# A change to a kernel

A Trainium2 kernel in raw Bass. Each change is traced through the code before it is run; then its result is given, and at the end why.

## The inputs

From the reference program:

~~~python
D_MODEL = 1024
BATCH = 1
SEQ = 512
DEPTH = 1
D_RNN = D_MODEL
RNN_BLOCKS = 16
RNN_BLOCK_W = D_RNN // RNN_BLOCKS
CONV_W = 4
LRU_C = 8.0
HEAD_DIM = 64
N_Q_HEADS = D_MODEL // HEAD_DIM
N_KV_HEADS = 4
GQA_GROUP = N_Q_HEADS // N_KV_HEADS
WINDOW = 128
ATTN_BLOCK = WINDOW
ROPE_THETA = 10000.0
Q_W = N_Q_HEADS * HEAD_DIM
KV_W = N_KV_HEADS * HEAD_DIM
D_FF = 4 * D_MODEL
PLE_DIM = 256
NORM_EPS = 1e-6
IN_WIDTHS = [D_RNN, D_RNN, Q_W, KV_W, KV_W, D_MODEL, D_MODEL]
IN_TOTAL = int(sum(IN_WIDTHS))
SPLIT_IDX = [int(v) for v in np.cumsum(IN_WIDTHS)[:-1]]
DEPTH_2 = 2
ROPE_THETA_2 = 500000.0
MAX_POS_OFFSET = 4096
A_HEAD_DIM = 64
A_HEADS = D_MODEL // (2 * A_HEAD_DIM)
A_ROT = A_HEAD_DIM // 4
A_PATTERNS = ((128, 1), (512, 4), (2048, 16))
B_HEADS = D_MODEL // 128
B_Q_LORA = 3 * D_MODEL // 8
B_KV_LORA = D_MODEL // 4
B_NOPE = 64
B_ROPE = 32
B_V = 64
C_HEAD_DIM = 64
C_HEADS = D_MODEL // (2 * C_HEAD_DIM)
C_ROT = C_HEAD_DIM // 4
CONV_WIDTH = 3
Q_BLOCK = 128
def setup_inputs(seed=0):
    out = dict(first_inputs(seed))
    for name, value in second_inputs(seed + 1).items():
        if name != "x":
            out[name + "_2"] = value
    return out
def setup_inputs(seed=0):
    import zlib
    import numpy as np
    out = dict(_drawn_inputs(seed))
    spreads = {}
    factors = {'g_mix': 8.0,
     'conv_b': 3.671,
     'b_rg': 8.0,
     'b_ig': 8.0,
     'q_gain': 8.0,
     'k_gain': 8.0,
     'sinks': 25.058,
     'g_mlp': 3.841,
     'g_ple': 64.0,
     'ab_q_norm_2': 44.296,
     'ab_w_q_up_2': 4.503,
     'ab_kv_norm_2': 64.0,
     'c_subln_2': 26.367,
     'ffn_conv_b_2': 8.0}
    for name, (base, spread) in spreads.items():
        noise = np.random.default_rng([zlib.crc32(name.encode()), seed]).standard_normal(out[name].shape)
        drawn = base * np.exp(spread * noise) if base else spread * noise
        out[name] = __import__('jax').numpy.asarray(drawn.astype(out[name].dtype))
    for name, factor in factors.items():
        out[name] = (out[name] * factor).astype(out[name].dtype)
    return out
~~~

## The kernel

This version passes the check below. Parts that the changes do not touch are left out, as marked.

~~~python
import math
from collections import deque
from contextlib import ExitStack
import numpy as np
import concourse.bass as bass
from concourse import mybir
ALU = mybir.AluOpType
ACT = mybir.ActivationFunctionType
AX = mybir.AxisListType
F32 = mybir.dt.float32
F32R = mybir.dt.float32r
I32 = mybir.dt.int32
P = 128
S = 512
D = 1024
KT = D // P
HD = 64
# ... lines 18 to 22 left out
Q_LORA, KV_LORA = 3 * D // 8, D // 4
QL, KVL = Q_LORA // P, KV_LORA // P
B_HEADS, B_NOPE, B_ROPE, B_V = D // 128, 64, 32, 64
B_DIM = B_NOPE + B_ROPE
C_HEADS = 8
ALPHA = 4 ** 0.25
RMS_EPS, LN_EPS = 1e-6, 1e-5
LRU_C = 8.0
# ... lines 31 to 37 stand in the diff
            ("q_gain", 1), ("k_gain", 1), ("g_mlp", KT), ("g_ple", KT), ("q_norm", QL), ("kv_norm", KVL),
            ("subln", 1), ("ln_mix_g", 2 * KT), ("ln_mix_b", 2 * KT), ("ln_ffn_g", 2 * KT),
            ("ln_ffn_b", 2 * KT), ("ffn_conv_w", 2 * 3 * FT2), ("ffn_conv_b", 2 * FT2),
            ("freq_ac", 1), ("sign_ac", 1), ("freq_b", 1), ("sign_b", 1)]
# ... lines 42 to 46 left out
class Engine:
    def __init__(self, engine, sem):
        self.engine, self.sem, self.count, self.waited, self.last = engine, sem, 0, {}, None
    def wait(self, *tokens):
        for t in tokens:
            if t is None:
                continue
            if isinstance(t, list):
                self.wait(*t)
                continue
            sem, value = t
            key = sem.name
            if self.waited.get(key, 0) < value:
                self.waited[key] = value
                self.engine.wait_ge(sem, value)
    def push(self, fn, after=()):
        self.wait(*after)
        self.last = fn(self.engine)
    def mark(self):
        self.count += 1
        self.last.then_inc(self.sem, 1)
        return (self.sem, self.count)
    def step(self, fn, after=()):
        self.push(fn, after)
        return self.mark()
class Loads:
    def __init__(self, sem):
        self.sem, self.count = sem, 0
    def load(self, eng, out, in_, after=()):
        self.count += 16
        eng.push(lambda e: e.dma_start(out, in_), after)
        eng.last.then_inc(self.sem, 16)
        return (self.sem, self.count)
class Buf:
    def __init__(self, ap):
        self.ap, self.ready, self.free, self.open, self.used = ap, [], [], False, 0
class Pair:
    def __init__(self, hi, lo):
        self.hi, self.lo, self.ready, self.free = hi, lo, [], []
def f32(ap):
    return ap.bitcast(F32)
def program(nc, ctx, dram, n_chunks):
    sb = lambda name, shape, dt=F32: ctx.enter_context(nc.sbuf_tensor(name, shape, dt))
    sem = lambda name: ctx.enter_context(nc.semaphore(name))
    pe, act = Engine(nc.tensor, sem("pe_done")), Engine(nc.scalar, sem("act_done"))
    dve, pool = Engine(nc.vector, sem("dve_done")), Engine(nc.gpsimd, sem("pool_done"))
# ... lines 93 to 96 left out
    x_sb = sb("x_resid", [P, KT, S])
    a_hi, a_lo = sb("a_hi", [P, KT, S], F32R), sb("a_lo", [P, KT, S], F32R)
    h_hi, h_lo = sb("h_hi", [P, KT, S], F32R), sb("h_lo", [P, KT, S], F32R)
    m_sb = sb("m_tiles", [P, KT, S])
    t_sb = sb("t_tiles", [P, 8, S])
    qk_hi, qk_lo = sb("qk_hi", [P, 4, S], F32R), sb("qk_lo", [P, 4, S], F32R)
    v_hi, v_lo = sb("v_hi", [P, 2, 4, P], F32R), sb("v_lo", [P, 2, 4, P], F32R)
    pt_hi, pt_lo = sb("pt_hi", [P, 2, S], F32R), sb("pt_lo", [P, 2, S], F32R)
# ... lines 105 to 110 stand in the diff
    small = sb("small", [P, 128])
    psum = [ctx.enter_context(nc.psum_tensor(f"bank{i}", [P, S], F32)) for i in range(8)]
    ACC = 2
    bank = [Buf(b[:, :]) for b in psum]
    x = [Buf(x_sb[:, k, :]) for k in range(KT)]
    a = [Pair(a_hi[:, k, :], a_lo[:, k, :]) for k in range(KT)]
    h = [Pair(h_hi[:, k, :], h_lo[:, k, :]) for k in range(KT)]
    m = [Buf(m_sb[:, k, :]) for k in range(KT)]
    t = [Buf(t_sb[:, k, :]) for k in range(8)]
    qk = [Pair(qk_hi[:, k, :], qk_lo[:, k, :]) for k in range(4)]
# ... lines 121 to 126 stand in the diff
    ld = {}
    def load(name, out, in_, after=(), queue=sp):
        if name not in ld:
# ... lines 130 to 137 left out
    slot_hi = [w_hi[:, s, :] for s in range(SPLIT_SLOTS)]
# ... lines 139 to 143 left out
    idle_slots = deque([*range(SPLIT_SLOTS), EXTRA_B])
    retired = {EXTRA_A}
    slot_of, chunk_loaded, chunk_split = {}, {}, {}
# ... lines 147 to 151 left out
    def split_chunk(c):
        r, s = c % RAW_SLOTS, idle_slots.popleft()
        slot_of[c] = s
        free = [slot_used[s], chunk_loaded[c]]
        if stream["round_on_dve"]:
            rounded = dve.step(lambda e: e.tensor_copy(slot_hi[s], raw[:, r, :]), free)
        else:
            rounded = act.step(lambda e: e.activation(slot_hi[s], raw[:, r, :], ACT.Copy), free)
        rest = pool.step(lambda e: e.tensor_tensor(slot_lo[s], raw[:, r, :], f32(slot_hi[s]), ALU.subtract),
                         free + [rounded])
        chunk_split[c] = [rounded, rest]
        raw_read[r] = [rounded, rest]
        load_chunk(c + RAW_SLOTS)
    for c in range(RAW_SLOTS):
        load_chunk(c)
    got_mats = load("mats", mats[:, :, :], dram["mats"])
    def retire_slots(*slots):
        retired.update(slots)
        for s in slots:
            if s in idle_slots:
                idle_slots.remove(s)
    def return_slots(*slots):
# ... lines 174 to 186 stand in the diff
    def product(out, lhs_hi, lhs_lo, rhs_hi, rhs_lo, start, stop):
        pe.push(lambda e: e.matmul(out, lhs_hi, rhs_hi, start=start, stop=False))
        pe.push(lambda e: e.matmul(out, lhs_hi, rhs_lo, start=False, stop=False))
        pe.push(lambda e: e.matmul(out, lhs_lo, rhs_hi, start=False, stop=stop))
    put_off = []
    def later(tiles, steps):
        put_off.append([tiles, steps])
    def flush():
        while put_off:
            put_off.pop(0)[1]()
    def products(jobs, operand, kts=None):
        kts = list(range(len(operand))) if kts is None else kts
        for _, _, b in jobs:
            assert not b.open
            b.open = True
        for i, kt in enumerate(kts):
            for name, nt, b in jobs:
                hi, lo, ends = weight(name, kt, nt)
                if i == 0:
                    pe.wait(*b.free)
                pe.wait(*operand[i].ready)
                product(b.ap, hi, lo, operand[i].hi, operand[i].lo, i == 0, i == len(kts) - 1)
                if ends is not None:
                    slot_used[ends] = [pe.mark()]
                    if ends not in retired:
                        idle_slots.append(ends)
                last = i == len(kts) - 1
                if last:
                    done = (pe.sem, pe.count) if ends is not None else pe.mark()
                    b.ready, b.open = [done], False
                    use_count[0] += 1
                    b.used = use_count[0]
                if not last or b is not jobs[-1][2]:
                    due = [p for p in put_off if p[0] <= 1]
                    for p in put_off:
                        p[0] -= 1
                    for p in due:
                        put_off.remove(p)
                        p[1]()
                    yield
        for o in operand:
            o.free = [done]
        return done
    def linear(name, nt, operand, b, kts=None):
        return products([(name, nt, b)], operand, kts)
# ... lines 232 to 235 left out
        for i, (_, _, b) in enumerate(group):
# ... lines 237 to 254 left out
    def ring(name, things):
        ring_at[name] = ring_at.get(name, -1) + 1
        return things[ring_at[name] % len(things)]
    def acc(first, last):
        b = min((b for b in bank[first:last] if not b.open), key=lambda b: b.used)
        use_count[0] += 1
        b.used = use_count[0]
        return b
    wait_vec = [got_vec]
    def split(src, ready, dst, lo_engine, hi_engine=None, rows=slice(0, P)):
        hi_engine = hi_engine or act
        free = list(dst.free)
        if hi_engine is act:
            r = act.step(lambda e: e.activation(dst.hi[rows], src[rows], ACT.Copy), [ready, free])
        else:
            r = dve.step(lambda e: e.tensor_copy(dst.hi[rows], src[rows]), [ready, free])
        q = lo_engine.step(lambda e: e.tensor_tensor(dst.lo[rows], src[rows], f32(dst.hi[rows]), ALU.subtract),
                           [ready, free, r])
# ... lines 273 to 286 stand in the diff
    small_ready = [pool.step(lambda e: e.memset(small[:, 0:1], RMS_EPS)),
                   pool.step(lambda e: e.memset(small[:, 1:2], LN_EPS))]
    class Moments:
        def __init__(self, parts):
            self.parts, self.k = parts, 0
        def add(self, src, ready):
            i = self.k % len(self.parts)
            eng, acc = (dve, pool)[i], self.parts[i]
            if self.k < len(self.parts):
                if eng is dve:
                    done = dve.step(lambda e: e.tensor_copy(acc.ap, src), [ready, acc.ready, acc.free])
                else:
                    done = act.step(lambda e: e.activation(acc.ap, src, ACT.Copy), [ready, acc.ready, acc.free])
            else:
                done = eng.step(lambda e: e.tensor_tensor(acc.ap, acc.ap, src, ALU.add), [ready, acc.ready])
            acc.ready, acc.free = [done], []
            self.k += 1
            return done
        def add_square(self, src, ready, tmp):
            i = self.k % len(self.parts)
            if self.k < len(self.parts):
                acc = self.parts[i]
                sq = act.step(lambda e: e.activation(acc.ap, src, ACT.Square), [ready, acc.ready, acc.free])
                acc.ready, acc.free = [sq], []
                self.k += 1
                return sq
            sq = act.step(lambda e: e.activation(tmp.ap, src, ACT.Square), [ready, tmp.ready, tmp.free])
# ... lines 314 to 328 stand in the diff
            tmp = ring("norm_t", t[0:2])
            g = dve.step(lambda e: e.tensor_scalar(tmp.ap, x[k].ap, col(gain, k), None, ALU.mult),
# ... lines 331 to 377 stand in the diff
    sm = lambda i: small[:, 8 + KT * i:8 + KT * (i + 1)]
    lam_abs, lam_e, lam_s, lam_s2, lam_acc, c_lru = (sm(i) for i in range(6))
    w = dve.step(lambda e: e.tensor_scalar(lam_abs, lam, -1.0, None, ALU.mult), [wait_vec])
    w = dve.step(lambda e: e.tensor_tensor(lam_abs, lam_abs, lam, ALU.max), [w])
    w = act.step(lambda e: e.activation(lam_e, lam_abs, ACT.Exp, scale=-1.0), [w])
    w = dve.step(lambda e: e.tensor_scalar(lam_s, lam_e, 2.0, None, ALU.add), [w])
    w = dve.step(lambda e: e.reciprocal(lam_s, lam_s), [w])
# ... lines 385 to 394 left out
    def recurrent_branch():
# ... lines 396 to 398 left out
        def convolve(n, b, done):
            xr, xc = roles(n)["xr"], roles(n)["xc"]
            e1 = dve.step(lambda e: e.tensor_tensor(xr.ap, b.ap, rstd.ap, ALU.mult), [done, rstd.ready, xr.ready, xr.free])
            b.free = [e1]
            e2 = act.step(lambda e: e.activation(xc.ap, xr.ap, ACT.Identity, bias=col("conv_b", n),
                                                 scale=col("conv_w", 3 * KT + n)), [e1, xc.ready, xc.free, wait_vec])
            for d in (1, 2, 3):
                e2 = dve.step(lambda e: e.scalar_tensor_tensor(
# ... lines 407 to 418 left out
        def recur(n):
# ... lines 420 to 423 left out
            e2 = act.step(lambda e: e.activation(th.ap, r.ap, ACT.Tanh, scale=c_col), [th.ready, th.free])
            wv = r
            e3 = dve.step(lambda e: e.tensor_tensor(wv.ap, av.ap, av.ap, ALU.mult), [e1, e2])
            e3 = dve.step(lambda e: e.scalar_tensor_tensor(wv.ap, wv.ap, 1.0, th.ap, ALU.add, ALU.mult), [e2, e3])
# ... lines 428 to 439 left out
        for n in range(KT + 1):
# ... lines 441 to 446 left out
            if n < KT:
# ... lines 448 to 450 left out
                e1 = dve.step(lambda e: e.tensor_tensor(gl.ap, b.ap, rstd.ap, ALU.mult), [done, gl.ready, gl.free])
# ... lines 452 to 454 left out
        dst.ready = [load(f"rope{i}", dst.ap, dram["rope1"][i])]
# ... lines 456 to 459 left out
    band_ready = act.step(lambda e: e.activation(band_r, t[7].ap[:, 0:2 * P], ACT.Copy), [got_band])
    t[7].free = [band_ready]
    ident_ready = act.step(lambda e: e.activation(ident_r[:, :], ident, ACT.Copy), [got_mats])
    sinks = small[:, 64:64 + N_Q]
    got_sinks = load("sinks", sinks, dram["sinks"])
    neg_sinks_ready = dve.step(lambda e: e.tensor_scalar(sinks, sinks, -1.0, None, ALU.mult), [got_sinks])
    q_gain8 = small[:, 2:3]
    got_gain = dve.step(lambda e: e.tensor_scalar(q_gain8, col("q_gain"), HD ** -0.5, None, ALU.mult), [wait_vec])
# ... lines 468 to 474 stand in the diff
        b.free = [d]
        src.free = [swapped, c]
        cos_t.free, sin_t.free = [c], [d]
        r = dve.step(lambda e: e.tensor_tensor(s1.ap, s1.ap, s0.ap, ALU.add), [c, d])
# ... lines 479 to 485 stand in the diff
        done = pe.mark()
        src.free.append(done)
        seen = b.ap.rearrange("p (t d) -> p t d", t=4)
        prev = [done]
        for k, cols in parts:
            at = slice(k * HD, (k + 1) * HD)
            r = act.step(lambda e: e.activation(vv[k].hi[:, :, at], seen[:, :, cols], ACT.Copy), [prev, vv[k].free, zeros_v])
# ... lines 493 to 496 left out
        b.free = prev
    stats_sb = sb("stats_sb", [P, 48])
    stat_at = [0]
    def stat_cols():
        at = stat_at[0]
# ... lines 502 to 516 stand in the diff
            s.ready, s.free = [e1], []
            if kind == "v":
                continue
# ... lines 520 to 534 stand in the diff
        width = P if n == 0 else 2 * P
        rows = slice(par * HD, (par + 1) * HD)
        cols = slice(n * P, (n + 1) * P)
        keys = slice((n + 1) * P - width, (n + 1) * P)
        for jj in range(2):
            b = ring("scores", bank[3:5])
            view = b.ap.rearrange("p (h c) -> p h c", h=2)[:, :, 0:width]
            pe.wait(b.free, key.ready, band_ready, ident_ready)
            for u in range(2):
                q = h[4 * g + 2 * jj + u]
                pe.wait(*q.ready)
# ... lines 546 to 559 left out
            e2 = dve.step(lambda e: e.tensor_tensor(nm, nm, neg_sink, ALU.min), [e1, neg_sinks_ready])
            e3 = dve.step(lambda e: e.tensor_tensor(es, nm, neg_sink, ALU.subtract), [e2])
# ... lines 562 to 566 left out
            e3 = act.step(lambda e: e.activation(es, es, ACT.Exp), [e3])
            e4 = dve.step(lambda e: e.tensor_tensor(z, z, es, ALU.add), [ex, e3])
            e4 = dve.step(lambda e: e.reciprocal(z, z), [e4])
            p_t.ready = [dve.step(lambda e: e.tensor_scalar(pview[:, u, :], pview[:, u, :], z[:, u:u + 1], None, ALU.mult), [e4, ex])
                         for u in range(2)]
            p_t.free = []
            yield
    def window_values(g, n, par):
# ... lines 575 to 581 stand in the diff
                pe.push(lambda e: e.transpose(b.ap[:, j * P:(j + 1) * P], pv, ident))
            done = pe.mark()
            for p_t in probs:
                p_t.free = [done]
            dst = ring("pt", pt)
            b.free = split(b.ap, done, dst, dve)
            yield
            if par == 0 and cb == 0:
                pe.wait(*o.free)
            tt = n + cb - (width - 1)
            pe.wait(dst.ready, vv[par].ready)
# ... lines 593 to 597 left out
        if par == 1:
            oview = o.ap.rearrange("p (j q) -> p j q", j=4)
            cols = slice(n * P, (n + 1) * P)
# ... lines 601 to 607 left out
    def window_attention(g):
        units = [(n, par) for n in range(4) for par in range(2)]
        for i in range(len(units) + 1):
# ... lines 611 to 615 left out
            while going:
                going = False
                for s in (soft, vals):
                    if next(s, "end") != "end":
                        going = True
                        yield
    window_out = [[], []]
# ... lines 623 to 629 stand in the diff
            m[n].ready, m[n].free = [e1], []
            yield
    both_halves = [(0, slice(0, HD)), (1, slice(HD, P))]
    weave((qkv_first(0), 6 * KT))
    flush()
    weave((qkv_first(1), 6 * KT), (window_attention(0), WINDOW_STEPS))
    flush()
# ... lines 637 to 641 left out
    def gated_attention(n, b, done):
        e1 = dve.step(lambda e: e.tensor_tensor(m[n].ap, m[n].ap, b.ap, ALU.mult), [done, m[n].ready])
        b.free = [e1]
# ... lines 645 to 651 left out
    def gate_a(n, b, done):
        e1 = dve.step(lambda e: e.tensor_tensor(t[n].ap, b.ap, rstd.ap, ALU.mult), [done, t[n].ready, t[n].free])
        b.free = [e1]
        e1 = act.step(lambda e: e.activation(t[n].ap, t[n].ap, ACT.Sigmoid), [e1])
        t[n].ready, t[n].free = [e1], []
    def merge(n, b, done):
        e2 = dve.step(lambda e: e.tensor_tensor(t[n].ap, t[n].ap, b.ap, ALU.mult), [done, t[n].ready])
        b.free = [e2]
        e3 = dve.step(lambda e: e.tensor_tensor(m[n].ap, m[n].ap, t[n].ap, ALU.add), [e2, m[n].ready])
        t[n].ready, t[n].free = [e3], []
# ... lines 662 to 671 stand in the diff
        c1, c2 = 6.28125, float(round((2 * math.pi - 6.28125) * 2 ** 21) / 2 ** 21)
        c3 = 2 * math.pi - c1 - c2
        edge = float(np.nextafter(np.float32(math.pi), np.float32(0)))
# ... lines 675 to 677 left out
        pos.ready, pos.free = [w], []
# ... lines 679 to 689 left out
        n_.ready, n_.free = [w], []
# ... lines 691 to 693 left out
        ang.ready, ang.free = [c], []
        cos_t.ready, sin_t.ready = [c], [s]
        cos_t.free, sin_t.free = [], []
    def load_p(rows):
        for k in range(PLE_KT):
            got = load("p", m[7].ap, rows[k * P:(k + 1) * P, :], [m[7].free, m[7].ready])
            m[7].ready, m[7].free = [got], split(m[7].ap, got, qk[k], pool)
    def squared_relu(j, b, done):
        s = ring("ffn", t[0:4])
        e1 = dve.step(lambda e: e.scalar_tensor_tensor(s.ap, b.ap, 0.0, rstd.ap, ALU.max, ALU.mult),
                      [done, s.ready, s.free, rstd.ready])
        b.free = [e1]
# ... lines 706 to 712 stand in the diff
        def add_down(n, b, done, last=grp == N_GRP - 1):
# ... lines 714 to 719 stand in the diff
    def project_p(layer, n_from, n_to):
        for n in range(n_from, n_to):
            c = acc(0, 6)
            done = yield from linear(f"w_ple_proj{layer}", n, qk[0:2], c)
            e = act.step(lambda e: e.activation(m[n].ap, c.ap, ACT.Copy), [done, m[n].ready, m[n].free])
# ... lines 725 to 727 left out
    def embed(layer, src, dst, scaled):
        def gate(n, b, done):
            g = ring("ple", t[0:2])
            if scaled:
                e1 = dve.step(lambda e: e.tensor_tensor(g.ap, b.ap, rstd.ap, ALU.mult), [done, g.ready, g.free, rstd.ready])
# ... lines 733 to 737 left out
            e2 = dve.step(lambda e: e.tensor_tensor(g.ap, m[n].ap, g.ap, ALU.mult), [m[n].ready, e1])
            m[n].free = [e2]
            e3 = dve.step(lambda e: e.tensor_tensor(x[n].ap, x[n].ap, g.ap, ALU.add), [e2, x[n].ready, x[n].free])
# ... lines 741 to 758 left out
        mt.ready, mt.free = [q], [r]
        mask_ready += [r, q]
    def softmax_map(q, k, rows, probs, mask=False, combine=None):
        waiting = None
        for qt in range(4):
            b = ring("scores", bank[ACC:5])
            pe.wait(b.free, q.ready, k.ready)
            cols = slice(qt * P, (qt + 1) * P)
            product(b.ap, q.hi[rows, cols], q.lo[rows, cols], k.hi[rows], k.lo[rows], True, not mask)
            if mask:
                pe.wait(mask_ready)
# ... lines 770 to 777 left out
            e2 = act.step(lambda e: e.activation(p_t.ap, b.ap, ACT.Exp, bias=nm, accum_out=z), [e1, p_t.ready, p_t.free])
            b.free = [e2]
            p_t.ready, p_t.free = [e2], []
            def normalise(z=z, p_t=p_t, first=probs[qt], e2=e2):
                e3 = dve.step(lambda e: e.reciprocal(z, z), [e2])
# ... lines 783 to 785 left out
                else:
                    e3 = dve.step(lambda e: e.tensor_tensor(z, z, combine[0], ALU.mult), [e3, combine[1]])
# ... lines 788 to 790 left out
            if waiting is not None:
                waiting()
            waiting = normalise
            if qt < 3:
                yield
        waiting()
        yield
    def times_values(probs, v, o, first, last):
# ... lines 799 to 805 stand in the diff
                done = pe.mark()
                for p_t in probs:
                    p_t.free = [done]
                dst = ring("pt", pt)
                b.free = split(b.ap, done, dst, dve)
            if pending is not None:
                c, src = pending
                if c == 0 and first:
                    pe.wait(*o.free)
                pe.wait(src.ready, v.ready)
# ... lines 816 to 822 left out
        o.free = split(o.ap, o.ready, dst, dve)
    def qkv_of(prefix, n, dst, values, s0, s1):
        banks = {}
        if n == 0:
            banks = {"q": acc(3, 5), "k": acc(3, 5)}
            yield from products([(prefix + kind, n, b) for kind, b in banks.items()], a if prefix == "ab_" else h)
        for kind in ("q", "k", "v"):
# ... lines 830 to 845 left out
    def mixture_softmax(i):
        pair, rows = (i // 2) % 2, slice((i % 2) * HD, (i % 2 + 1) * HD)
# ... lines 848 to 862 left out
    def gain_latent(mom, i, gain, at):
        sq = mom.add_square(m[i].ap, m[i].ready, m[6])
        g = dve.step(lambda e: e.tensor_scalar(m[i].ap, m[i].ap, col(gain, at), None, ALU.mult), [m[i].ready, sq, wait_vec])
        m[i].ready, m[i].free = [g], []
    def half_of(steps, n):
        for _ in range(n):
# ... lines 869 to 877 left out
        scratch.ready, scratch.free = [r], []
        cos_t.free, sin_t.free = [d], [c]
        return r
    kpe, kpe_raw, rstd_kv = a[QL + KVL], m[QL + KVL], m[7]
    def norm_latents():
        r = rotate_rows(kpe_raw, m[6])
        for i in range(QL):
            m[i].free = split(m[i].ap, m[i].ready, a[i], pool if i % 2 else dve)
        kv_mom = Moments([rstd_kv])
        for i in range(QL, QL + KVL):
            gain_latent(kv_mom, i, "kv_norm", i - QL)
# ... lines 889 to 900 stand in the diff
        s = m[0]
        done = yield from linear("ab_q_up", hh, a[0:QL], b)
        e1 = dve.step(lambda e: e.tensor_tensor(s.ap, b.ap, rstd.ap, ALU.mult), [done, s.ready, s.free, rstd.ready])
        b.free = [e1]
        s.ready = [e1]
        r = rotate_rows(s, m[1])
        s.ready, s.free = [r], split(s.ap, r, q_dst, pool, rows=slice(0, B_DIM))
# ... lines 908 to 910 left out
        done = yield from linear("ab_kv_up", hh, a[QL:QL + KVL], b2)
        e1 = dve.step(lambda e: e.tensor_tensor(s2.ap, b2.ap, rstd_kv.ap, ALU.mult), [done, s2.ready, s2.free, rstd_kv.ready])
        rstd_kv.free = [e1]
        b2.free = [e1]
        k_free = list(k_dst.free)
        s2.ready, s2.free = [e1], split(s2.ap, e1, k_dst, pool, rows=slice(0, B_NOPE))
# ... lines 917 to 925 left out
    N_A, N_AB = 8, 8 + B_HEADS
# ... lines 927 to 931 left out
    for slot in range(N_AB + 3):
        part, steps = None, 1
        if slot < N_A:
            if slot % 2 == 0:
                main = qkv_mixture(slot // 2)
            part, steps = (half_of(main, PAIR_STEPS // 2) if slot % 2 == 0 else main), PAIR_STEPS // 2
        elif slot == N_A:
            flush()
            rotary_tables(col("freq_b"), col("sign_b"), cos_t, m[6], rstd)
# ... lines 941 to 946 stand in the diff
            out_jobs, out_steps = first_two("ab_w_out", h)
            part, steps = half_of(out_steps, KT), KT
        else:
            part, steps = out_steps, KT
        soft = slot - 2
        vals = slot - 3
        softmax = None if not 0 <= soft < N_AB else mixture_softmax(soft) if soft < N_A else latent_softmax(soft - N_A)
        values = None if not 0 <= vals < N_AB else mixture_values(vals) if vals < N_A else latent_values(vals - N_A)
        weave((part, steps, 0.5 if slot == N_A + 1 else 0.0), (softmax, 4), (values, 10 if slot == N_AB + 2 else 5))
        if slot % 2 == 1 and slot < N_A:
            later(2, lambda u=slot // 2: head_values(m[6 + u % 2], [(0, slice(0, HD))]))
        if slot % 2 == 0 and 2 <= slot < N_A:
# ... lines 959 to 965 stand in the diff
        if slot == N_A + 1:
            return_slots(EXTRA_A, EXTRA_B)
            slot_used[EXTRA_A] = slot_used[EXTRA_B] = [(pe.sem, pe.count)]
    def project_norm(name, layer, src, dst, p_rows, first):
        mom = Moments([t[0], t[1]])
# ... lines 971 to 977 stand in the diff
        outputs([(name, n) for n in range(at, KT)], src, lambda i, b, done: add(at + i, b, done), together=0)
        layer_norm_x(mom, "ln_mix_g", "ln_mix_b", layer, dst, project_p(layer + 1, 0, KT // 2))
    def conv_ffn(layer, src, hidden):
        def hidden_tile(j, ft, b, done_g, up):
            s = ring("ffn", t[2:6])
            taps = [col("ffn_conv_w", (layer * 3 + i) * FT2 + ft) for i in range(3)]
            bias = col("ffn_conv_b", layer * FT2 + ft)
            e1 = act.step(lambda e: e.activation(s.ap, b.ap, ACT.Identity, bias=bias, scale=taps[1]),
                          [done_g, s.ready, s.free, wait_vec])
            e1 = dve.step(lambda e: e.scalar_tensor_tensor(s.ap[:, 1:S], b.ap[:, 0:S - 1], taps[0], s.ap[:, 1:S], ALU.mult, ALU.add), [e1])
            e1 = dve.step(lambda e: e.scalar_tensor_tensor(s.ap[:, 0:S - 1], b.ap[:, 1:S], taps[2], s.ap[:, 0:S - 1], ALU.mult, ALU.add), [e1])
# ... lines 989 to 991 left out
            e2 = dve.step(lambda e: e.tensor_tensor(s.ap, s.ap, c.ap, ALU.mult), [e1, c.ready])
            c.free = [e2]
            s.ready, s.free = [e2], split(s.ap, e2, hidden[j], dve)
        mom = Moments([t[0], t[1]])
        gate, up = f"ffn_gate{layer}", f"ffn_up{layer}"
        for g0 in range(0, FT2, KT):
# ... lines 998 to 1005 left out
            for j in range(at, n_j):
                b, c = acc(0, 6), acc(0, 6)
                done_g = run(linear(gate, g0 + j, src, b))
                def queue_up():
                    run(linear(up, g0 + j, src, c))
                    return c
# ... lines 1012 to 1018 stand in the diff
    project_norm("ab_w_out", 0, h, a, dram["p1"], out_jobs)
    rotary_tables(col("freq_ac"), col("sign_ac"), t[6], m[6], m[7])
    conv_ffn(0, a, h)
    embed(1, a, h, False)
    lam_raw = m[6].ap[:, 0:4 * HD]
# ... lines 1024 to 1033 left out
    subln = small[:, 6:7]
    got_subln = dve.step(lambda e: e.tensor_scalar(subln, col("subln"), 1.0 - LAMBDA_INIT, None, ALU.mult), [wait_vec])
    def qkv_diff(hh):
        yield from qkv_of("c_", hh, qk[2 * (hh % 2):2 * (hh % 2) + 2], m[2], m[3], lambda: rstd)
    def diff_values_split(hh):
        b, s, v = acc(0, ACC), m[2], vv[hh % 2]
        pe.wait(b.free, s.ready)
        for tt in range(4):
            pe.push(lambda e: e.transpose(b.ap[:, tt * P:(tt + 1) * P], s.ap[:, tt * P:(tt + 1) * P], ident))
        done = pe.mark()
        s.free = [done]
        view = Pair(v.hi.rearrange("p t d -> p (t d)"), v.lo.rearrange("p t d -> p (t d)"))
        view.free = v.free
        b.free = split(b.ap, done, view, dve)
        v.ready, v.free = view.ready, []
    def diff_softmax(hh):
        q, k = qk[2 * (hh % 2)], qk[2 * (hh % 2) + 1]
        probs = t[4 * (hh % 2):4 * (hh % 2) + 4]
        yield from softmax_map(q, k, slice(0, HD), probs)
        yield from softmax_map(q, k, slice(HD, P), probs, combine=(neg_lam, got_lam))
    def diff_values(hh):
        yield from times_values(t[4 * (hh % 2):4 * (hh % 2) + 4], vv[hh % 2], bank[7], True, True)
        o, mom = m[4], Moments([m[5]])
        e1 = act.step(lambda e: e.activation(o.ap, bank[7].ap, ACT.Copy), [bank[7].ready, o.ready, o.free])
        o.ready, o.free = [e1], []
# ... lines 1059 to 1072 stand in the diff
            part, steps = qkv_diff(slot), 3 * KT
        elif slot == C_HEADS:
            flush()
            out_jobs, out_steps = first_two("c_w_out", a)
            part, steps = half_of(out_steps, KT), KT
        else:
            part, steps = out_steps, KT
        weave((part, steps),
              (diff_softmax(slot - 1) if 0 <= slot - 1 < C_HEADS else None, 8),
              (diff_values(slot - 2) if 0 <= slot - 2 < C_HEADS else None, 18 if slot == C_HEADS + 1 else 6))
        if slot < C_HEADS:
            later(2, lambda hh=slot: diff_values_split(hh))
    project_norm("c_w_out", 1, a, h, dram["p2"], out_jobs)
# ... lines 1086 to 1090 left out
    sp.wait((stored.sem, stored.count))
# ... lines 1092 to 1100 left out
def kernel(**inputs):
# ... lines 1102 to 1186 left out
    n_chunks = -(-n_weight_tiles() // CHUNK_TILES)
# ... lines 1188 to 1195 left out
    dram["out"] = nc.dram_tensor("out", (D, S), F32, kind="ExternalOutput").ap()
# ... lines 1197 to 1206 left out
~~~

## The check

Each version is built for the chip and then run in the instruction-level simulator with its race detector on. The run must end, and the outputs must be finite and agree with the reference within bounds. A version can fail by a data race, a semaphore race, a deadlock, NaN or inf, wrong values, a read of memory that it has not written, or a refusal by the build. The simulator fills memory that was never written with NaN and refuses most reads of bytes that still belong to an earlier tile. The race detector takes semaphore waits and drains, with what follows from them, as order. Queue order serves between TensorE's matmuls and transposes, except in the row-tile case below; on another engine it does not order a compute instruction's write after an earlier compute instruction's read, whatever the distance. It also counts as data races, when nothing orders them, two engines on one PSUM bank and 32-partition quadrant, reads included; two matmuls from different row tiles of one tiling mode into one bank and quadrant; and two Pool instructions in which different Q7 cores both read or both write the same 16 partitions, the cores being counted from each operand's start partition. A wait on an engine's compute instruction covers its earlier compute instructions. Most reads of SBUF or PSUM bytes last written under another tensor's name are refused, padding included.

## Change 1, to the kernel above

~~~diff
--- before.py
+++ after.py
@@ -31,7 +31,7 @@
 LAMBDA_INIT = 0.8 - 0.6 * math.exp(-0.3)
 MASKED = -float(2 ** 99)
 CHUNK_TILES = 8
-FILLER_1 = 3
+FILLER_1, FILLER_2 = 3, 2
 RAW_SLOTS, SPLIT_SLOTS = 3, 3
 EXTRA_A, EXTRA_B = SPLIT_SLOTS, SPLIT_SLOTS + 1
 VEC_COLS = [("g_mix", KT), ("conv_w", 4 * KT), ("conv_b", KT), ("b_rg", KT), ("b_ig", KT), ("lam", KT),
@@ -105,6 +105,7 @@
     mask_hi, mask_lo = sb("mask_hi", [P, 4, S], F32R), sb("mask_lo", [P, 4, S], F32R)
     cos_sb, sin_sb = sb("cos_sb", [P, S]), sb("sin_sb", [P, S])
     rstd_sb = sb("rstd_sb", [P, S])
+    inv_sb = sb("inv_sb", [P, 4, 8])
     vec = sb("vec", [P, N_VEC])
     mats = sb("mats", [P, len(MATS), P])
     ident_r = sb("ident_r", [P, P], F32R)
@@ -121,6 +122,7 @@
     vv = [Pair(v_hi[:, k], v_lo[:, k]) for k in range(2)]
     pt = [Pair(pt_hi[:, k, :], pt_lo[:, k, :]) for k in range(2)]
     cos_t, sin_t, rstd = Buf(cos_sb[:, :]), Buf(sin_sb[:, :]), Buf(rstd_sb[:, :])
+    inv_cols = [Buf(inv_sb[:, i, :]) for i in range(4)]
     ident, ones, ones_head, swap_half, swap_rot = (mats[:, i, :] for i in range(len(MATS)))
     def col(name, i=0):
         return vec[:, VEC_AT[name] + i:VEC_AT[name] + i + 1]
@@ -174,13 +176,16 @@
         for s in slots:
             retired.discard(s)
             idle_slots.append(s)
+    def split_ahead(most=len(slot_hi)):
+        while idle_slots and most and len(chunk_split) < n_chunks:
+            split_chunk(len(chunk_split))
+            most -= 1
     def weight(name, kt, nt):
         i = len(order)
         order.append((name, kt, nt))
         c, j = divmod(i, CHUNK_TILES)
         if j == 0:
-            while idle_slots and len(chunk_split) < n_chunks:
-                split_chunk(len(chunk_split))
+            split_ahead()
             pe.wait(*chunk_split[c])
         s, at = slot_of[c], slice(j * P, (j + 1) * P)
         return slot_hi[s][:, at], slot_lo[s][:, at], (s if j == CHUNK_TILES - 1 else None)
@@ -273,14 +278,6 @@
         dst.ready = [r, q]
         dst.free = []
         return [r, q]
-    def inverse_root(b, ready, out, scale, eps, tmp, rows=P):
-        root = act.step(lambda e: e.activation(tmp.ap[0:rows], b.ap[0:rows], ACT.Sqrt, bias=eps_col(eps)[0:rows], scale=scale),
-                        [ready, tmp.ready, tmp.free, small_ready])
-        b.free = [root]
-        inv = dve.step(lambda e: e.reciprocal(out.ap[0:rows], tmp.ap[0:rows]), [root, out.ready, out.free])
-        tmp.ready, tmp.free = [inv], []
-        out.ready, out.free = [inv], []
-        return inv
     EPS_AT = {RMS_EPS: 0, LN_EPS: 1}
     def eps_col(eps):
         return small[:, EPS_AT[eps]:EPS_AT[eps] + 1]
@@ -314,15 +311,53 @@
             tmp.ready = [sq]
             tmp.free = [self.add(tmp.ap, [sq])]
             return sq
-        def total(self, b, matrix=None):
-            matrix = ones if matrix is None else matrix
+        def total(self, b, one_more):
             pe.wait(b.free, got_mats)
             for i, acc in enumerate(self.parts):
-                pe.push(lambda e: e.matmul(b.ap, matrix, acc.ap, start=i == 0, stop=i == len(self.parts) - 1), [acc.ready])
+                pe.push(lambda e: e.matmul(b.ap, ones, acc.ap, start=i == 0, stop=False), [acc.ready])
+            pe.push(lambda e: e.matmul(b.ap, ones, one_more.ap, start=False, stop=True), [one_more.ready])
+            done = pe.mark()
+            one_more.free = [done]
+            for acc in self.parts:
+                acc.free = [done]
+            b.ready = [done]
+        def inverse_root(self, b, scale, eps, per_head=False, factor=None):
+            n = 2 if per_head else 1
+            cols = ones_head[:, 0:P:HD] if per_head else ones[:, 0:1]
+            pe.wait(b.free, got_mats, *[acc.ready for acc in self.parts])
+            for tt in range(4):
+                for i, acc in enumerate(self.parts):
+                    pe.push(lambda e: e.matmul(b.ap[:, tt * n:(tt + 1) * n], acc.ap[:, tt * P:(tt + 1) * P], cols,
+                                               start=i == 0, stop=i == len(self.parts) - 1))
             done = pe.mark()
             for acc in self.parts:
                 acc.free = [done]
-            b.ready = [done]
+            return root_of_columns(b, n, done, self.parts[0], scale, eps, factor)
+    def root_of_columns(b, n, done, spread, scale, eps, factor=None):
+        inv = ring("inv", inv_cols)
+        iv = inv.ap[:, 0:4 * n]
+        b.open = True
+        w = act.step(lambda e: e.activation(iv, b.ap[:, 0:4 * n], ACT.Sqrt, bias=eps_col(eps), scale=scale), [done, inv.free, small_ready])
+        w = dve.step(lambda e: e.reciprocal(iv, iv), [w])
+        if factor is not None:
+            w = dve.step(lambda e: e.tensor_scalar(iv, iv, factor, None, ALU.mult), [w])
+        w = dve.step(lambda e: e.tensor_copy(spread.ap.rearrange("p (g d) -> p g d", g=4 * n),
+                                             iv.unsqueeze(2).to_broadcast([P, 4 * n, P // n])), [w, spread.ready, spread.free])
+        inv.free, spread.ready = [w], [w]
+        def transpose():
+            pe.wait(w)
+            for tt in range(4):
+                pe.push(lambda e: e.transpose(b.ap[:, tt * P:(tt + 1) * P], spread.ap[:, tt * P:(tt + 1) * P], ident))
+            b.ready, b.open = [pe.mark()], False
+            spread.free = list(b.ready)
+        return transpose
+    def rstd_from(mom, b, out, scale, eps, factor=None):
+        transpose = mom.inverse_root(b, scale, eps, factor=factor)
+        def end():
+            transpose()
+            w = act.step(lambda e: e.activation(out.ap, b.ap, ACT.Copy), [b.ready, out.ready, out.free])
+            b.free, out.ready, out.free = [w], [w], []
+        return end
     def rms_norm(gain, dst):
         mom = Moments([t[4], t[5]])
         def tile(k):
@@ -331,47 +366,63 @@
                          [x[k].ready, tmp.ready, tmp.free, wait_vec])
             x[k].free.append(g)
             tmp.ready, tmp.free = [g], split(tmp.ap, g, dst[k], dve if k % 2 else pool)
+        def square(k):
             x[k].free.append(mom.add_square(x[k].ap, x[k].ready, ring("norm_s", t[2:4])))
         def finish():
-            mom.total(bank[7])
-            inverse_root(bank[7], bank[7].ready, rstd, 1.0 / D, RMS_EPS, t[6])
-        return tile, finish
+            later(3, rstd_from(mom, bank[7], rstd, 1.0 / D, RMS_EPS))
+        return tile, square, finish
     def add_to_x(n, b, done, x_scale=1.0):
         add = dve.step(lambda e: e.scalar_tensor_tensor(x[n].ap, x[n].ap, x_scale, b.ap, ALU.mult, ALU.add),
                        [x[n].ready, x[n].free, done])
         b.free = [add]
         x[n].ready, x[n].free = [add], []
     def layer_norm_x(mom, g, b, layer, dst, filler):
-        mom.total(bank[7])
+        mom.total(bank[7], x[KT - 1])
         mu = t[6]
         mean = act.step(lambda e: e.activation(mu.ap, bank[7].ap, ACT.Copy, scale=1.0 / D), [bank[7].ready, mu.ready, mu.free])
         mu.ready, mu.free = [mean], []
         bank[7].free = [mean]
-        mom = Moments([t[4], t[5]])
+        for _ in range(FILLER_1):
+            next(filler, None)
+        sums = bank[6]
         for k in range(KT):
-            eng = pool if k % 3 == 2 else dve
+            eng = pool if k % 3 == 1 else dve
             c = eng.step(lambda e, k=k: e.tensor_tensor(x[k].ap, x[k].ap, mu.ap, ALU.subtract),
                          [mean, x[k].ready, x[k].free])
             mu.free.append(c)
-            x[k].ready = [c]
-            x[k].free = [mom.add_square(x[k].ap, c, ring("norm_s", t[2:4]))]
-        for _ in range(FILLER_1):
+            sq = ring("norm_s", t[2:6])
+            done = act.step(lambda e: e.activation(sq.ap, x[k].ap, ACT.Square), [c, sq.ready, sq.free])
+            x[k].ready, x[k].free = [c], [done]
+            pe.wait(done, sums.free if k == 0 else None)
+            for tt in range(4):
+                pe.push(lambda e: e.matmul(sums.ap[:, tt:tt + 1], sq.ap[:, tt * P:(tt + 1) * P], ones[:, 0:1],
+                                           start=k == 0 and tt == 0, stop=k == KT - 1 and tt == 3))
+            done = pe.mark()
+            sq.ready, sq.free = [done], []
+        transpose = root_of_columns(sums, 1, done, sq, 1.0 / D, LN_EPS)
+        for _ in range(FILLER_2):
             next(filler, None)
-        mom.total(bank[6])
-        inverse_root(bank[6], bank[6].ready, rstd, 1.0 / D, LN_EPS, t[7])
+        transpose()
+        w = act.step(lambda e: e.activation(rstd.ap, bank[6].ap, ACT.Copy), [bank[6].ready, rstd.ready, rstd.free])
+        bank[6].free = [w]
         for k in range(KT):
             eng = pool if k % 3 == 2 else dve
             c = eng.step(lambda e, k=k: e.tensor_tensor(x[k].ap, x[k].ap, rstd.ap, ALU.mult),
-                         [rstd.ready, x[k].ready, x[k].free])
+                         [w, x[k].ready, x[k].free])
             y = act.step(lambda e, k=k: e.activation(x[k].ap, x[k].ap, ACT.Identity,
                                                      bias=col(b, layer * KT + k), scale=col(g, layer * KT + k)),
                          [c, wait_vec])
             x[k].ready = [y]
             x[k].free = split(x[k].ap, y, dst[k], dve if k % 2 else pool, dve)
         run(filler)
-    norm_tile, norm_finish = rms_norm("g_mix", a)
+    norm_tile, norm_square, norm_finish = rms_norm("g_mix", a)
+    split_ahead(1)
     for k in range(KT):
         norm_tile(k)
+        if k == 3:
+            split_ahead(1)
+    for k in range(KT):
+        norm_square(k)
     later(3, norm_finish)
     ATANH_TERMS = 9
     lam = vec[:, VEC_AT["lam"]:VEC_AT["lam"] + KT]
@@ -468,7 +519,7 @@
     zeros_v = [pool.step(lambda e: e.memset(f32(part[:, k, :, :])[:, :, (1 - k) * HD:(2 - k) * HD], 0.0))
                for part in (v_hi, v_lo) for k in range(2)]
     def rotate(src, dst, matrix, s0, s1):
-        b = acc(0, 3)
+        b = acc(0, 2)
         swapped = pe.step(lambda e: e.matmul(b.ap, matrix, src.ap, start=True, stop=True), [b.free, src.ready, got_mats])
         c = pool.step(lambda e: e.tensor_tensor(s0.ap, src.ap, cos_t.ap, ALU.mult), [src.ready, s0.ready, s0.free, cos_t.ready])
         d = dve.step(lambda e: e.tensor_tensor(s1.ap, b.ap, sin_t.ap, ALU.mult), [swapped, s1.ready, s1.free, sin_t.ready])
@@ -479,7 +530,7 @@
         s0.ready, s0.free = [r], []
         s1.ready, s1.free = [r], split(s1.ap, r, dst, pool)
     def head_values(src, parts):
-        b = acc(0, 3)
+        b = acc(0, 2)
         pe.wait(b.free, src.ready, got_mats)
         for tt in range(4):
             pe.push(lambda e: e.transpose(b.ap[:, tt * P:(tt + 1) * P], src.ap[:, tt * P:(tt + 1) * P], ident))
@@ -502,15 +553,17 @@
         stat_at[0] = (at + 4) % 48
         return stats_sb[:, at:at + 4]
     def qkv_first(g):
-        banks = {("k", 0): acc(0, 3), ("q", 0): acc(0, 3)}
-        yield from products([("w_k", g, banks["k", 0]), ("w_q", 4 * g, banks["q", 0])], a)
+        banks = {}
+        if g == 0:
+            banks = {("k", 0): acc(0, 2), ("q", 0): acc(0, 2)}
+            yield from products([("w_k", g, banks["k", 0]), ("w_q", 4 * g, banks["q", 0])], a)
         for kind, j in [("k", 0)] + [("q", j) for j in range(4)] + [("v", 0)]:
             if (kind, j) in banks:
                 b = banks[kind, j]
                 done = b.ready[0]
             else:
-                b = acc(0, 3)
-                done = yield from linear("w_q" if kind == "q" else "w_v", 4 * g + j if kind == "q" else g, a, b)
+                b = acc(0, 2)
+                done = yield from linear("w_" + kind, 4 * g + j if kind == "q" else g, a, b)
             s = ring("qkv", m[0:3]) if kind != "v" else m[7]
             e1 = dve.step(lambda e: e.tensor_tensor(s.ap, b.ap, rstd.ap, ALU.mult), [done, rstd.ready, s.ready, s.free])
             b.free = [e1]
@@ -520,15 +573,17 @@
             mom = Moments([ring("head_sq", m[3:5])])
             mom.add_square(s.ap, e1, None)
             def norm(mom=mom, s=s, kind=kind, j=j):
-                bh = acc(0, 3)
-                mom.total(bh, ones_head)
-                inv = mom.parts[0]
-                e2 = inverse_root(bh, bh.ready, inv, 1.0 / HD, RMS_EPS, m[5])
-                gain = q_gain8 if kind == "q" else col("k_gain")
-                e3 = dve.step(lambda e: e.scalar_tensor_tensor(s.ap, s.ap, gain, inv.ap, ALU.mult, ALU.mult), [e2, got_gain])
-                s.ready, inv.ready, inv.free = [e3], [e3], []
-                later(5 if j == 3 else 8, lambda: rotate(s, qk[g % 2] if kind == "k" else h[4 * g + j], swap_half, m[6], ring("rot1", t[4:6])))
-            later(2 + (kind == "q" and j == 0), norm)
+                bh = bank[2]
+                assert not bh.open
+                transpose = mom.inverse_root(bh, 1.0 / HD, RMS_EPS, per_head=True)
+                def scale():
+                    transpose()
+                    gain = q_gain8 if kind == "q" else col("k_gain")
+                    e3 = dve.step(lambda e: e.scalar_tensor_tensor(s.ap, s.ap, gain, bh.ap, ALU.mult, ALU.mult), [bh.ready, s.ready, got_gain])
+                    s.ready, bh.free = [e3], [e3]
+                later(2, scale)
+                later(4, lambda: rotate(s, qk[g % 2] if kind == "k" else h[4 * g + j], swap_half, m[6], ring("rot1", t[4:6])))
+            later(5 if (kind, j) == ("q", 0) else 2, norm)
             yield
     def window_softmax(g, n, par):
         key = qk[g % 2]
@@ -575,7 +630,7 @@
         width, o = (1 if n == 0 else 2), bank[7]
         probs = [t[2 * par], t[2 * par + 1]]
         for cb in range(width):
-            b = ring("probs_t", bank[5:7])
+            b = acc(5, 7)
             pe.wait(b.free, got_mats, probs[0].ready, probs[1].ready)
             for j in range(4):
                 pv = probs[j // 2].ap.rearrange("p (h c) -> p h c", h=2)[:, j % 2, cb * P:(cb + 1) * P]
@@ -623,7 +678,7 @@
     WINDOW_STEPS = 16 + 22
     def gate_b_early():
         for n in range(KT):
-            b = acc(0, 3)
+            b = acc(0, 2)
             done = yield from linear("w_gate_b", n, a, b)
             e1 = dve.step(lambda e: e.tensor_tensor(m[n].ap, b.ap, rstd.ap, ALU.mult), [done, m[n].ready, m[n].free])
             b.free = [e1]
@@ -662,10 +717,11 @@
         m[n].ready, m[n].free = [e3], split(m[n].ap, e3, a[n], dve if n % 2 else pool)
     outputs([("w_gate_a", n) for n in range(KT)], a, gate_a, together=0)
     outputs([("w_rnn_proj", n) for n in range(KT)], h, merge, together=0)
-    norm_tile, norm_finish = rms_norm("g_mlp", h)
+    norm_tile, norm_square, norm_finish = rms_norm("g_mlp", h)
     def add_mixed(n, b, done):
         add_to_x(n, b, done)
         norm_tile(n)
+        norm_square(n)
     outputs([("w_out", n) for n in range(KT)], a, add_mixed)
     later(3, norm_finish)
     def rotary_tables(freq, sign, ang, n_, pos):
@@ -706,7 +762,7 @@
         e2 = act.step(lambda e: e.activation(s.ap, s.ap, ACT.Square), [e1])
         s.ready, s.free = [e2], split(s.ap, e2, a[j], dve)
     load_p(dram["p0"])
-    ple_tile, ple_finish = rms_norm("g_ple", h)
+    ple_tile, ple_square, ple_finish = rms_norm("g_ple", h)
     N_GRP = D_FF1 // D
     for grp in range(N_GRP):
         outputs([("w_up", grp * KT + j) for j in range(KT)], h, squared_relu, together=0 if grp else 4)
@@ -714,6 +770,7 @@
             add_to_x(n, b, done)
             if last:
                 ple_tile(n)
+                ple_square(n)
         outputs([("w_down", n) for n in range(KT)], a, add_down, list(range(grp * KT, (grp + 1) * KT)))
         if grp == 1:
             rotary_tables(col("freq_ac"), col("sign_ac"), t[5], t[6], t[7])
@@ -799,7 +856,7 @@
         pending = None
         for ct in range(5):
             if ct < 4:
-                b = ring("probs_t", bank[5:7])
+                b = acc(5, 7)
                 pe.wait(b.free, *[p_t.ready for p_t in probs])
                 for qt in range(4):
                     pe.push(lambda e, qt=qt, ct=ct: e.transpose(b.ap[:, qt * P:(qt + 1) * P], probs[qt].ap[:, ct * P:(ct + 1) * P], ident))
@@ -889,12 +946,8 @@
             m[i].free = split(m[i].ap, m[i].ready, a[i], pool if i % 2 else dve)
         kpe_raw.ready, kpe_raw.free = [r], split(kpe_raw.ap, r, kpe, dve, rows=PE_ROWS)
         q_total, kv_total = acc(0, ACC), acc(0, ACC)
-        q_mom.total(q_total)
-        inverse_root(q_total, q_total.ready, rstd, 1.0 / Q_LORA, RMS_EPS, rstd)
-        w = dve.step(lambda e: e.tensor_scalar(rstd.ap, rstd.ap, B_DIM ** -0.5, None, ALU.mult), [rstd.ready])
-        rstd.ready = [w]
-        kv_mom.total(kv_total)
-        inverse_root(kv_total, kv_total.ready, rstd_kv, 1.0 / KV_LORA, RMS_EPS, rstd_kv)
+        return (rstd_from(q_mom, q_total, rstd, 1.0 / Q_LORA, RMS_EPS, factor=B_DIM ** -0.5),
+                rstd_from(kv_mom, kv_total, rstd_kv, 1.0 / KV_LORA, RMS_EPS))
     def qkv_latent(hh):
         q_dst, k_dst = qk[2 * (hh % 2)], qk[2 * (hh % 2) + 1]
         b = acc(0, ACC)
@@ -941,6 +994,9 @@
             q_mom = Moments([rstd])
             part, steps = latents(), LATENT_STEPS
         elif slot < N_A + 1 + B_HEADS:
+            if slot == N_A + 1:
+                for end in latent_ends:
+                    end()
             part, steps = qkv_latent(slot - N_A - 1), 2 * HEAD_STEPS
         elif slot == N_A + 1 + B_HEADS:
             flush()
@@ -959,7 +1015,7 @@
             later(2, lambda u=slot // 2 - 1: head_values(m[6 + u % 2], [(1, slice(HD, P))]))
         if slot == N_A:
             head_values(m[7], [(1, slice(HD, P))])
-            norm_latents()
+            latent_ends = norm_latents()
         if N_A < slot <= N_A + B_HEADS:
             j = slot - N_A - 1
             later(1, lambda j=j: head_values(m[2 + j % 2], [(j % 2, slice(HD, P))]))
@@ -971,7 +1027,8 @@
         load_p(p_rows)
         def add(n, b, done):
             add_to_x(n, b, done, ALPHA)
-            x[n].free = [mom.add(x[n].ap, x[n].ready)]
+            if n < KT - 1:
+                x[n].free = [mom.add(x[n].ap, x[n].ready)]
         for _, n, b in first:
             add(n, b, b.ready[0])
         at = len(first)
@@ -1012,7 +1069,7 @@
                 hidden_tile(j, g0 + j, b, done_g, queue_up)
             def add_down(n, b, done, first=g0 == 0, last=g0 + n_j == FT2):
                 add_to_x(n, b, done, ALPHA if first else 1.0)
-                if last:
+                if last and n < KT - 1:
                     x[n].free = [mom.add(x[n].ap, x[n].ready)]
             outputs([(f"ffn_down{layer}", n) for n in range(KT)], hidden[0:n_j], add_down, list(range(g0, g0 + n_j)))
         layer_norm_x(mom, "ln_ffn_g", "ln_ffn_b", layer, src, project_p(layer + 1, KT // 2, KT))
@@ -1059,14 +1116,15 @@
         bank[7].free = [e1]
         mom.add_square(o.ap, e1, None)
         def norm():
-            b = ring("probs_t", bank[5:7])
-            mom.total(b)
-            inv = m[5]
-            e2 = inverse_root(b, b.ready, inv, 1.0 / P, LN_EPS, inv)
-            e3 = dve.step(lambda e: e.scalar_tensor_tensor(o.ap, o.ap, subln, inv.ap, ALU.mult, ALU.mult), [e2, got_subln])
-            o.ready, inv.ready, inv.free = [e3], [e3], []
-            o.free = split(o.ap, e3, a[hh], pool)
-        later(3, norm)
+            b = acc(5, 7)
+            transpose = mom.inverse_root(b, 1.0 / P, LN_EPS)
+            def scale():
+                transpose()
+                e3 = dve.step(lambda e: e.scalar_tensor_tensor(o.ap, o.ap, subln, b.ap, ALU.mult, ALU.mult), [b.ready, o.ready, got_subln])
+                o.ready, b.free = [e3], [e3]
+                o.free = split(o.ap, e3, a[hh], pool)
+            later(2, scale)
+        later(2, norm)
         yield
     for slot in range(C_HEADS + 2):
         if slot < C_HEADS:
~~~

### Trace

1. Hunks in order.
   - Constant FILLER_2 = 2 is added.
   - `inv_sb` [P,4,8] is added (128 B per partition), with four `inv_cols`.
   - Chunk splitting moves into `split_ahead`.
   - The old `inverse_root` goes.
   - `Moments.total` gains `one_more`. New: `Moments.inverse_root`, `root_of_columns`, `rstd_from`.
   - `rms_norm` returns three functions.
   - `layer_norm_x` sums squares on TensorE in `bank[6]`, with squares in t[2:6].
   - `rotate`, `head_values`, `qkv_first` and `gate_b_early` use banks 0-1; head norms use bank 2.
   - The probs transposes and the last head norm use `acc(5, 7)`.
   - `norm_latents` returns two ends, run at slot N_A + 1.
   - `x[KT - 1]` skips `mom.add`.
   - The diff norm splits into `norm` and `scale`.

2. Splitting. `most` defaults to the slot count and idle slots cannot outnumber it, so the call in `weight` does what the old loop did. The two `split_ahead(1)` calls go through `split_chunk`, which waits `slot_used[s], chunk_loaded[c]`. Order of chunks is unchanged.

3. `total`. Seven adds (n = 0..6) fill both parts, and the eighth term comes from `x[KT - 1]` with `[one_more.ready]`. `one_more.free = [done]` replaces a list that `add_to_x` had just emptied. The subtract then waits `x[k].free`. The sum is complete and the write is ordered after the read.

4. Column sums, one part per head (n = 2). lhsT is `acc.ap[:, tt*P:(tt+1)*P]` and rhs is `ones_head[:, 0:P:HD]`, [P,2], so the output is [token, head] at columns 2tt..2tt+1. With n = 1 and two parts, tt = 0 runs start then accumulate, and tt = 1 starts again. Does that second start spoil tt = 0? The Trainium skill's PSUM page says `first_mm` clears bits, not data; tt = 0 is already complete, so its data stands.

5. LN squares. Start is only at `k == 0 and tt == 0`. Columns 1, 2, 3 find cleared bits and overwrite; k = 1..7 add. This is the PSUM page's idiom of one start for groups on disjoint columns. The filler takes `acc(0, 6)`, so bank 6 is untouched.

6. `root_of_columns`. Sqrt reads b after `done`; reciprocal, optional factor and spread each wait `w`. Spread column tt·128 + hd·64 + d holds iv[p, 2tt+hd]; transposed, row hd·64 + d has that head's value for token p. Transposes overwrite the bank that ScalarE read: `pe.wait(w)` reaches that read through the DVE chain. Four ring entries are protected by `inv.free`.

7. Spread overwrites a part that TensorE just read: `acc.free = [done]` and `spread.free` is waited. In LN the spread is the last `sq`, with `sq.ready = [done]`. After the transpose, `spread.free = list(b.ready)` guards the next writer. For the q latent, spread and out are both `rstd`, for the kv latent both `rstd_kv`; the closing copy waits `b.ready`.

8. LN leaves `rstd.ready` stale. Later scratch use of rstd in `rotate` waits a matmul product of the normalised tiles; each went through `y` after `c` after `w`. The missing token is implied.

9. Head norms, g = 0. k queues norm at 2, q0 at 5. q1's linear gives 7 ticks: norm k at 2, scale at 4, norm q0 at 5, rotate k at 6, scale q0 at 7. q1's norm comes at q2's tick 2. `assert not bh.open` holds every time. Norm for q3 runs in v's ticks 2, 4 and 6. The squares ring m[3:5] is refilled for q1 after k's scale, for q2 after q0's.

10. Banks 0-1: could `acc(0, 2)` find both open? The two-bank product is now g == 0 only, before any rotate is queued. Otherwise one linear is open and rotate takes the other. At N_A, `head_values` and `rotate_rows` precede `q_total, kv_total`, and the ends run before `qkv_latent` asks for a bank. No empty choice in printed lines.

11. Deferred rstd. Finish at tick 3, end three ticks later at 6; a single linear has 7 ticks, so `rstd.ready` is new when `done` arrives. bank 7 is outside the printed `acc` ranges.

12. `acc(5, 7)`. Transposes set `b.free` by `split` before the next choice; the norm's bank is open until `scale`'s transpose, leaving the other bank. The next head's norm is a slot later.

13. Diff norm latency: 3 ticks before, 2 + 2 = 4 now. The `c_w_out` product needs a[6] at step 12 and a[7] at step 14 of 16 (two jobs by kt). Head 6 ends in slot C_HEADS, at the latest after step 7: ticks at steps 8..11 run norm at 9 and scale at 11, just before step 12.

14. Head 7 in slot C_HEADS + 1, weight 18 against 8. `times_values` seems to yield five times, so `later` is queued on the sixth call. If two product steps (8, 9) precede that call, scale runs at step 13's tick and a[7] is ready. If three precede it, scale runs at step 14's tick, after the a[7] product was emitted with a stale `ready`. The weave's body is left out: comparing 5/18 with 2/8 gives three, comparing 5.5/18 with 2.5/8 or 6/18 with 3/8 gives two. This stays open; it is not shown as a fault.

15. Operand legality. GpSimd touches only SBUF; the scalar_tensor_tensor in `scale` has one PSUM tensor input; transposes are fp32 into fp32. Space grows by 128 B in the printed hunks.

16. No printed line gives a certain fault. The riskiest access is the a[7] product at step 14, whose order rests on the weight 18 and the unseen weave. The riskiest closed one is the transpose over a bank just read, closed by `pe.wait(w)`. The forecast is a pass; failing that, stale a[7] would likely appear as wrong values.

Verdict before the run: it passes the check (chance of passing: 66 in 100).

### Result

The version failed with a data race.

~~~text
RaceCondition: Single-core race (core 0)
WRITE(m_tiles) without proper synchronization with prior op READ(m_tiles) which is PE instruction #8606, but this WRITE is only synchronized with PE instructions through #8602.
Prior Instruction I-18570 :  PE Matmult out=[dt.float32@bank5_set:[[512, 128], [1, 128]]] in=[dt.float32@mats_set:[[640, 128], [1, 128]], dt.float32@m_tiles_set+2560:[[4096, 128], [1, 128]]] start_tensor_calc=True stop_tensor_calc=True is_transpose=True tile_size=(128, 128) tile_position=(0, 0) 
Current Instruction I-18565 : ACT Activation wait:S[dve_done]>=1594 out=[dt.float32@m_tiles_set+2560:[[4096, 128], [1, 512]]] in=[dt.float32@m_tiles_set+2048:[[4096, 128], [1, 512]], 0, 1, 0] func=ActivationFunctionType.Square  update:S[act_done]++1
~~~

## Trying a fix

Offset 2560 is m[5]. I-18570, PE #8606, is the first transpose of `scale`, reading the spread; I-18565 is the next head's `add_square` from m[4] (2048), the write. It was emitted earlier, so no token could order it. #8603-#8605 fit one `product` between them. Likely heads 6 and 7: head 6 queues after step 7, `norm` runs at 9, `scale` at 11; head 7's copy and square come after step 10. Change 1 stretched 3 ticks to 2 + 2. m[4] is overwritten too, before head 6's `scale` reads it. Head 7, queued before step 11, would scale at 14, after a[7]'s product. The repair must finish head 6 before head 7's copy and a[7]'s split before step 14: one tick each cures all three; new tiles would leave a[7] late.

~~~diff
--- before.py
+++ after.py
@@ -1124,6 +1124,6 @@
                 o.ready, b.free = [e3], [e3]
                 o.free = split(o.ap, e3, a[hh], pool)
-            later(2, scale)
-        later(2, norm)
+            later(1, scale)
+        later(1, norm)
         yield
     for slot in range(C_HEADS + 2):
~~~

Head 6 should run `norm` at step 8 and `scale` at 9, before head 7's copy and square, which then wait the new `free` tokens of m[4] and m[5]. Head 7 should scale at 12, so a[7] is ready before step 14. The transposes still wait `w`, and no space or bank is added. The risk is the unseen weave placing head 7 earlier, or a fault late in the run; a pass is likely. Chance of passing: 87 in 100.

The patched version passed the check.

The run confirms that running `norm` and `scale` each one tick after it is queued removes the race; the patched version was not run on a chip. The patch cures the fault, since head 6's `scale` is emitted before head 7's copy and square, which can then wait for its tokens. That order rests on the left-out weave: a head 7 placed before head 6's `scale` would bring the fault back.

"would scale at 14, after a[7]'s product" guesses at the left-out weave: queueing one step earlier fits #8603-#8605 too and gives 13. No run shows a late a[7], so "cures all three" and "new tiles would leave a[7] late" are unproven.

## Why change 1 failed

The check takes semaphore waits as order, and a wait can name only a token that exists when it is emitted. `spread.free` gets its token inside `transpose()`, so a writer emitted before that call cannot wait for it.

Before the change, one `norm` call did the sum, the root and the scaling, leaving no gap between building the root and reading it. m[4] and m[5] were already held for the three ticks before that call; the change made it four ticks. A chip would be harmed too: the emission order itself puts head 7's data into head 6's result.

The trace in hindsight. Step 7 went wrong: "`spread.free = list(b.ready)` guards the next writer". It assumed that the transpose is emitted before the next writer of the same buffer. The line sits inside the deferred closure, so an earlier writer sees only `[w]` and the column sums' `done`.

Steps 13 and 14 held the contradiction. Step 13 let head 6's `scale` run as late as step 11; step 14 put the next head's sixth `times_values` call after two or three product steps of the same slot, and the copy and the square come in that call. Both steps asked only whether a[6] and a[7] were ready, never whether m[4] and m[5] were reused.

Step 12's "The next head's norm is a slot later" was false for the last pair: by those numbers both norms run in slot C_HEADS + 1.

Step 14's worry about a[7] stayed open; the patched version gives it more room.

To carry over. When a deferred step is split or delayed further, check that no buffer that it still reads is reused by the next unit before its last part is emitted, especially in the last, shortened pipeline slots. A free token set inside a deferred step does not hold back a writer emitted before it.
